# A change to a kernel

A Trainium2 kernel in Tile. Each change is traced through the code before it is run; then its result is given, and at the end why.

## The inputs

From the reference program:

~~~python
D_MODEL = 1024
BATCH = 1
SEQ = 2048
DEPTH = 2
DEC_BATCH = 1
DEC_SEQ = 64
PAST_LEN = 1024
CHUNK = 64
Q_BLOCK = 128
ROPE_THETA = 500000.0
RMS_EPS = 1e-6
NEG_INF = -1e30
N_AB_LAYERS = (DEPTH + 1) // 2
N_C_LAYERS = DEPTH // 2
A_HEADS = 8
A_NOPE = 64
A_ROPE = 32
A_QK = A_NOPE + A_ROPE
A_V = 64
A_Q_RANK = 384
A_KV_RANK = 256
A_WIDTH = A_HEADS * A_V
A_SCALE = A_QK ** -0.5
B_HEADS = 8
B_HEAD_DIM = 64
B_WIDTH = B_HEADS * B_HEAD_DIM
B_PAST_CHUNKS = 8
B_BAND = B_PAST_CHUNKS * CHUNK
B_MAX_REL = 128
B_SCALE = B_HEAD_DIM ** -0.5
C_HEADS = 16
C_KV_HEADS = 2
C_GROUP = C_HEADS // C_KV_HEADS
C_HEAD_DIM = 64
C_WIDTH = C_HEADS * C_HEAD_DIM
C_WINDOW = 128
C_PAST_CHUNKS = C_WINDOW // CHUNK
C_ROT = C_HEAD_DIM // 4
C_SCALE = C_HEAD_DIM ** -0.5
AB_SIZES = (A_Q_RANK, A_KV_RANK, A_ROPE, A_WIDTH, B_WIDTH, B_WIDTH, B_WIDTH, B_WIDTH)
AB_IN = A_Q_RANK + A_KV_RANK + A_ROPE + A_WIDTH + 4 * B_WIDTH
C_IN = 2 * C_WIDTH + 2 * C_KV_HEADS * C_HEAD_DIM
~~~

The reference program's inputs, by name, type and shape:

~~~text
x_prompt: float32 [1, 2048, 1024]
x_sample: float32 [1, 64, 1024]
cache_a_ckv: float32 [1, 1, 1024, 256]
cache_a_krope: float32 [1, 1, 1024, 32]
cache_b_k: float32 [1, 1, 512, 8, 64]
cache_b_v: float32 [1, 1, 512, 8, 64]
cache_c_k: float32 [1, 1, 128, 2, 64]
cache_c_v: float32 [1, 1, 128, 2, 64]
ab_pre_norm: float32 [1, 1024]
ab_post_norm: float32 [1, 1024]
ab_w_in: float32 [1, 1024, 3232]
ab_q_norm: float32 [1, 384]
ab_kv_norm: float32 [1, 256]
ab_w_uq: float32 [1, 384, 768]
ab_w_ukv: float32 [1, 256, 1024]
ab_rel_bias: float32 [1, 8, 257]
ab_w_out: float32 [1, 1024, 1024]
c_pre_norm: float32 [1, 1024]
c_post_norm: float32 [1, 1024]
c_w_in: float32 [1, 1024, 2304]
c_sinks: float32 [1, 16]
c_w_out: float32 [1, 1024, 1024]
~~~

## The kernel

This version passes the check below. Parts that the changes do not touch are left out, as marked.

~~~python
from contextlib import ExitStack
import concourse.bass as bass
import concourse.tile as tile
from concourse import mybir
from concourse._compat import with_exitstack
F32 = mybir.dt.float32
F32R = mybir.dt.float32r
I32 = mybir.dt.int32
AF = mybir.ActivationFunctionType
ALU = mybir.AluOpType
AX = mybir.AxisListType
PSUM = bass.MemoryType.PSUM
DRAM = bass.MemoryType.DRAM
SEQ, DS, PAST, DM = 2048, 64, 1024, 1024
T = SEQ + DS
TK = T + PAST
# ... lines 17 to 30 left out
def tok_tiles(c0, n):
    r = []
    o = 0
    while o < n:
# ... lines 35 to 39 left out
    nb = -(-w // most)
# ... lines 41 to 51 left out
def kernel_body(ctx, tc, a, o, upto=5):
    nc = tc.nc
    S = K()
    dma = nc.sync.dma_start
    def f(x):
        return x.bitcast(F32)
# ... lines 58 to 60 left out
    sG = scratch("sG", [1024, T])
    sQA = [scratch(f"sQA{i}", [512, T]) for i in range(2)]
    sQR = [scratch(f"sQR{i}", [8, 32, T]) for i in range(2)]
    sKA = [scratch(f"sKA{i}", [512, TK]) for i in range(2)]
    sKR = scratch("sKR", [128, TK])
    sVA = scratch("sVA", [8, SEQ, 128])
    sVS = scratch("sVS", [PAST + DS, 512])
    sQB = [scratch(f"sQB{i}", [512, SEQ]) for i in range(2)]
    sKB = [scratch(f"sKB{i}", [512, SEQ]) for i in range(2)]
    sVB = scratch("sVB", [8, SEQ, 128])
    sM = scratch("sM", [512, T])
    sMB = scratch("sMB", [512, T])
    sH = scratch("sH", [T, 1024])
    sKC = scratch("sKC", [128, 2, 2, T])
    sVC = scratch("sVC", [17 * 128, 256])
    sQC = [scratch(f"sQC{i}", [16, 64, T]) for i in range(2)]
    sGC = scratch("sGC", [1024, T])
# ... lines 78 to 80 left out
    qbs = const.tile([128, 4, DS], F32, name="qbs")
    kbs = const.tile([128, 4, DS], F32, name="kbs")
    vbs = const.tile([DS, 512], F32, name="vbs")
    small = ctx.enter_context(tc.tile_pool(name="small", bufs=4))
    def pools(st, side):
        def pool(name, bufs, space=None):
            if space is not None:
                return st.enter_context(tc.tile_pool(name=name, bufs=bufs, space=space, reuse_waits="tile"))
            return st.enter_context(tc.tile_pool(name=name, bufs=bufs, side=side, reuse_waits="tile"))
# ... lines 90 to 138 left out
        for t0, off, r in tok_tiles(c0, n):
# ... lines 140 to 154 left out
    def phase1():
        with ExitStack() as st:
# ... lines 157 to 166 left out
            def x_chunk(c0, n):
                return norm_chunk(px, xin, pt, lambda t0, r: a["x_prompt"][t0:t0 + r] if t0 < SEQ else a["x_sample"],
# ... lines 169 to 208 left out
            def ckv(W, X, c0, n, cT, base):
                krs = ev.tile([128, 512], F32R, name="ev")
                for t0, off, r in tok_tiles(c0, n):
# ... lines 212 to 231 left out
                    dst_c, dst_k = (o[2], o[3]) if t0 < SEQ else (o[8], o[9])
                    q0 = t0 if t0 < SEQ else 0
# ... lines 234 to 240 left out
            def cached(W):
                for half in range(2):
# ... lines 243 to 255 left out
                    dma(sKR[:, T + half * 512:T + half * 512 + 512], f(krs))
                    ukv(W, cT, 0, T + half * 512, 512)
                    for i in range(4):
                        ukv_v(W, cT, i * 128, None, 128, DS + half * 512 + i * 128)
# ... lines 260 to 304 left out
            def vb(W, X, c0, n, h0):
                for t0, off, r in tok_tiles(c0, n):
                    p = pm.tile([128, 512], F32, name="pm")
                    mm3(p[:r, :256], lambda x, k: X[:, x, k, off:off + r], lambda y, k: W[:, y, k, :], KT)
                    if t0 < SEQ:
# ... lines 310 to 312 left out
                    if SEQ - 512 <= t0 < SEQ:
                        e = ev.tile([128, 256], F32, name="ev")
                        copy(e, p[:, :256])
                        dma(o[5][t0 - SEQ + 512:t0 - SEQ + 640, h0 * 64:h0 * 64 + 256], e)
            def rows_out(p, w, row0, dst, c0):
                pass
            def fs(W, X, jj, c0, n, kind, j):
# ... lines 320 to 327 left out
                m = min(n, SEQ - c0)
# ... lines 329 to 332 left out
                if kind == "k" and c0 + n > SEQ - 512:
                    s0 = max(c0, SEQ - 512)
                    e = ev.tile([128, 512], F32, name="ev")
                    copy(e[:, :n - (s0 - c0)], p[:, s0 - c0:n])
                    for t0, off, r in tok_tiles(s0, c0 + n - s0):
# ... lines 338 to 341 left out
                        if t0 < SEQ:
                            dst = o[4][t0 - SEQ + 512:t0 - SEQ + 512 + r]
# ... lines 344 to 360 left out
            for hf in range(2):
# ... lines 362 to 370 left out
                for t0, off, r in tok_tiles(hb, HLEN[hf]):
                    ukv_v(W, cT, off, t0, r, 0 if t0 >= SEQ else None)
# ... lines 373 to 391 left out
    def phase2():
        with ExitStack() as st:
            pool = pools(st, "right")
            one, hd, qp = pool("one2", 1), pool("hd", 2), pool("qp2", 3)
            pp, ppt, ot, sc = pool("pp", 6), pool("ppt", 6), pool("ot", 2), pool("sc", 3)
            ps_s, ps_t, ps_o = pool("ps_s", 4, space=PSUM), pool("ps_t", 3, space=PSUM), pool("ps_o", 1, space=PSUM)
            KR = one.tile([128, TK], F32R, name="KR")
            mask = one.tile([128, 576], F32, name="mask")
            nc.gpsimd.memset(mask, 0.0)
            nc.gpsimd.memset(mask[0:64, 512:576], NEG)
            def load_head(h):
                H = K()
# ... lines 404 to 415 left out
                H.VS = hd.tile([128, 9, 64], F32, name="VS")
                dma(H.VS[:, 0:8], sVS[0:1024, r0:r0 + 64].rearrange("(b p) x -> p b x", p=128))
                dma(H.VS[:64, 8], sVS[1024:1088, r0:r0 + 64])
                return H
            def load_q(H, q0, n):
                Q = qp.tile([128, 3, 256], F32R, name="Q")
                r0 = H.h * 64
                for half in range(2):
                    for s in range(2):
                        dma(f(Q[half * 64:half * 64 + 64, s, :n]), sQA[half ^ s][r0:r0 + 64, q0:q0 + n])
                for qd in range(4):
                    dma(f(Q[qd * 32:qd * 32 + 32, 2, :n]), sQR[qd % 2][H.h, :, q0:q0 + n])
                return Q
            class Unit:
                def __init__(self, h, i):
# ... lines 431 to 434 left out
                    if self.sample:
                        self.r, self.k0, self.w = DS, SEQ, DS + PAST
                        self.Q, self.qo = load_q(self.H, SEQ, DS), 0
                        self.rsum = rs[:DS, 16, h % 2:h % 2 + 1]
                    else:
                        if i % 2 == 0:
                            self.H.Q = load_q(self.H, i * 128, 256)
                        self.r, self.k0, self.w = 128, 0, (i + 1) * 128
                        self.Q, self.qo = self.H.Q, (i % 2) * 128
# ... lines 444 to 448 left out
                def score(self, j):
# ... lines 450 to 452 left out
                    for x in range(3):
                        rhs = (self.H.KA if x < 2 else KR)[:, self.k0 + o0:self.k0 + o0 + n]
                        nc.tensor.matmul(s[:r, :n], self.Q[:, x, self.qo:self.qo + r], rhs, start=(x == 0), stop=(x == 2))
# ... lines 456 to 463 left out
                def exp(self, j):
                    if j == 0:
                        self.P = pp.tile([128, 2048], F32, name="P")
                        self.se = sc.tile([128, 4], F32, name="se", bufs=6) if self.nb > 1 else None
                    o0, n = self.parts[j]
                    r = self.r
                    acc = self.rsum if self.nb == 1 else self.se[:r, j:j + 1]
                    nc.scalar.activation(self.P[:r, o0:o0 + n], self.s.pop(j)[:r, :n], AF.Exp, bias=self.m[:r, 6:7],
                                         accum_out=acc)
# ... lines 473 to 479 left out
                def turn(self, b0):
                    i, e = self.i, self.i % 2
                    if e == 0:
                        self.H.PT[b0] = ppt.tile([128, 2, 4, 256], F32R, name="PT")
                    elif b0 not in self.H.PT:
                        self.H.PT[b0] = ppt.tile([128, 2, 4, 256], F32R, name="PT")
                        nc.gpsimd.memset(f(self.H.PT[b0][:, :, 0, 0:128]), 0.0)
                    PT = self.H.PT[b0]
# ... lines 488 to 493 left out
                    def low():
# ... lines 495 to 499 left out
                    if e == 1:
                        self.H.PT.pop(b0)
                    return low
            avq, late, extra = [], [], []
            accs = {}
            def av(task):
                h, i, b0, cnt, PT = task
                H = heads[h]
                if b0 == 0 and i % 4 == 1:
                    accs[h] = ps_o.tile([128, 2, 256], F32, name="acc")
                acc = accs[h]
                for b in range(cnt):
                    for x in range(2):
                        nc.tensor.matmul(acc[:, (i // 2) % 2], H.V[:, b0 + b], PT[:, x, b], start=(b0 + b == 0 and x == 0),
                                         stop=(b0 + b == i and x == 1))
                if b0 + cnt == i + 1 and i % 4 == 3:
                    OT = state[h // 2][0]
                    orow = slice((h % 2) * 64, (h % 2) * 64 + 64)
                    def evac():
                        tbm = sc.tile([64, 512], F32, name="tbm", bufs=2)
                        copy(tbm, acc[64:128].rearrange("p a q -> p (a q)"))
                        nc.vector.tensor_tensor(OT[orow, (i - 3) * 128:(i + 1) * 128],
                                                acc[0:64].rearrange("p a q -> p (a q)"), tbm, op=ALU.add)
                    late.append(evac)
            def sample_av(H, P):
                PT = ppt.tile([128, 9, DS], F32, name="PT")
                for b0, nb in ((0, 8), (8, 1)):
                    t = ps_t.tile([128, 8, DS], F32, name="t")
                    kk = 128 if nb == 8 else 64
                    for b in range(nb):
                        nc.tensor.transpose(t[:kk, b], P[:DS, (b0 + b) * 128:(b0 + b) * 128 + kk], ident[:DS, :DS])
                    copy(PT[:kk, b0:b0 + nb], t[:kk, :nb])
                acc = ps_o.tile([128, 2, 256], F32, name="acc")
                for b in range(9):
                    kk = 128 if b < 8 else 64
                    nc.tensor.matmul(acc[:64, 0, :DS], H.VS[:kk, b], PT[:kk, b], start=(b == 0), stop=(b == 8))
                return acc
            def finish(hp, OT, rs):
                ri = sc.tile([128, 17, 2], F32, name="ri", bufs=2)
                def piece(b0):
# ... lines 540 to 542 left out
                    c0, c1 = b0 * 128, min(T, (b0 + nb) * 128)
                    G = ot.tile([128, 512], F32, name="G")
                    dma(G[:, :c1 - c0], sG[hp * 128:hp * 128 + 128, c0:c1])
# ... lines 546 to 552 left out
                    nc.gpsimd.tensor_tensor(OT[:, c0:c1], OT[:, c0:c1], G[:, :c1 - c0], op=ALU.mult)
# ... lines 554 to 560 left out
            def open_step(st_):
                h, blocks = st_
                if blocks[0] == 0:
                    if h == 0:
                        heads[0] = load_head(0)
                    if h % 2 == 0:
                        state[h // 2] = (ot.tile([128, T], F32, name="OT"), sc.tile([128, 17, 2], F32, name="rsum", bufs=2))
# ... lines 568 to 570 left out
                return [Unit(h, i) for i in blocks]
            cur = open_step(steps[0])
            with tc.manual_schedule(engines={mybir.EngineType.PE, mybir.EngineType.DVE, mybir.EngineType.Activation}):
                for u in cur:
                    for j in range(u.nb):
                        u.score(j)
                for n in range(len(steps)):
                    nxt = open_step(steps[n + 1]) if n + 1 < len(steps) else []
                    for u in cur:
                        for j in range(u.nb):
                            u.exp(j)
                        u.sums()
                    pend, late = late, []
                    S_ = [(u, j) for u in nxt for j in range(u.nb)]
                    T_ = [(u, b0) for u in cur for b0 in u.groups()]
# ... lines 586 to 588 left out
                    while js < ns or jt < nt:
                        if js < ns and (jt >= nt or js - LEAD < (jt * ns) / max(nt, 1)):
                            S_[js][0].score(S_[js][1])
                            js += 1
                            if lows:
                                lows.pop(0)()
# ... lines 595 to 598 left out
                        else:
                            if len(lows) >= 3:
                                lows.pop(0)()
# ... lines 602 to 605 left out
                    if extra:
                        extra.pop(0)()
                    if cur[0].sample:
                        while avq:
                            av(avq.pop(0))
                        for fn in late:
                            fn()
                        late = []
                        h = cur[0].h
                        a_s = sample_av(cur[0].H, cur[0].P)
                        OT = state[h // 2][0]
                        late.append(lambda h=h, OT=OT, a_s=a_s: copy(OT[(h % 2) * 64:(h % 2) * 64 + 64, SEQ:T], a_s[:64, 0, :DS]))
                        if h % 2 == 1:
                            extra += finish(h // 2, *state[h // 2])
                    else:
                        keep = 0 if cur[0].i % 2 == 0 and len(cur) == 1 else AV_KEEP
                        while len(avq) > keep:
                            av(avq.pop(0))
                    cur = nxt
                for fn in late + extra:
                    fn()
    def load_wout(J, W, wk, src):
        sv = src.rearrange("(k p) c -> p k c", p=128)
        for k in range(KT):
            R = wk.tile([128, DM], F32, name="z", bufs=2)
            dma(R, sv[:, k])
            yield
            copy(W[:, 0, k], R)
            nc.gpsimd.tensor_tensor(W[:, 1, k], R, W[:, 0, k], op=ALU.subtract)
            if k % 2:
                yield
        J.loaded = True
    def out_proj(bank, wk, M, W, r, res, g_post):
# ... lines 639 to 641 left out
        for c in range(2):
            cs = slice(c * 512, c * 512 + 512)
            p = bank()
            for k in range(KT):
# ... lines 646 to 648 left out
                yield 1
            copy(z[:r, cs], p[:r])
            nc.scalar.activation(sq[:r], z[:r, cs], AF.Square, accum_out=ss[:r, c:c + 1])
        def tail():
            nc.gpsimd.tensor_tensor(ss[:r, 0:1], ss[:r, 0:1], ss[:r, 1:2], op=ALU.add)
            y = rstd_of(ss[:r, 0:1], r, DM, nc.gpsimd)
            yield
            yield
            for c in range(2):
                cs = slice(c * 512, c * 512 + 512)
                nc.vector.scalar_tensor_tensor(z[:r, cs], z[:r, cs], y, g_post[:r, cs], op0=ALU.mult, op1=ALU.mult)
                yield
            nc.gpsimd.tensor_tensor(res[:r], z[:r], res[:r], op=ALU.add)
            yield
        return tail()
    def projections(J, wk, W, g_post, put):
        while True:
            if not J.ready or not J.loaded:
                yield 0
                continue
            MM, x, t0, r = J.ready.pop(0)
            tail = yield from out_proj(J.bank, wk, MM, W, r, x, g_post)
            def store(tail=tail, t0=t0, r=r, x=x):
                yield from tail
                put(t0, r, x)
            J.tails.add(store())
            J.done += 1
    def jobs(banks):
        J = K()
        J.loaded, J.ready, J.made, J.done, J.banks, J.n, J.credit = False, [], 0, 0, banks, 0, 0.0
        J.side, J.tails, J.load, J.samp = Fill(), Fill(), Fill(), Fill()
        def bank():
            p, n = J.banks[J.n % len(J.banks)]
            J.n += 1
            return p.tile([128, 512], F32, name=n)
        def pump(rate):
            J.credit += rate
            while J.credit > 0:
                next(J.proj)
                J.credit -= 1
        def rest():
            J.load.pump(1)
            (J.side if J.side.q else J.samp).pump(1)
            J.tails.pump(1)
        J.bank, J.pump, J.rest = bank, pump, rest
        return J
    class Fill:
        def __init__(self):
            self.q = []
        def add(self, g):
            self.q.append(g)
        def pump(self, n):
            while n > 0 and self.q:
                try:
                    next(self.q[0])
                    n -= 1
                except StopIteration:
                    self.q.pop(0)
        def drain(self):
            self.pump(10 ** 9)
    ORDERED = {mybir.EngineType.PE, mybir.EngineType.DVE, mybir.EngineType.Activation}
    def phase3():
        with ExitStack() as st:
            pool = pools(st, "left")
            hd, one, ppt, pp = pool("hd3", 2), pool("one3", 1), pool("ppt3", 1), pool("pp3", 3)
# ... lines 714 to 718 left out
            bias = one.tile([128, 8, 640], F32, name="bias")
            def build_bias():
                E = scratch("sE", [8, 768])
                e8 = pp.tile([128, 640], F32, name="P")
# ... lines 723 to 729 left out
                for h in range(8):
                    b = pp.tile([128, 640], F32, name="P")
# ... lines 732 to 740 left out
            for i in range(NPT):
                PT = ppt.tile([128, 2, 6, 256], F32R, name=f"PT{i}")
# ... lines 743 to 746 left out
            def load_head(quad, h):
                H = K()
# ... lines 749 to 752 left out
                H.Q = hd.tile([128, 2, 512], F32R, name="Q")
                H.K = hd.tile([128, 1024], F32R, name="K")
                H.V = hd.tile([128, 8, 128], F32R, name="V")
                for half in range(2):
                    for s in range(2):
                        dma(f(H.Q[half * 64:half * 64 + 64, s]), sQB[half ^ s][r0:r0 + 64, q0:q0 + 512])
# ... lines 759 to 761 left out
            class Unit:
# ... lines 763 to 778 left out
                def score(self):
# ... lines 780 to 785 left out
                    for c in range(nb):
                        for x in range(2):
                            nc.tensor.matmul(s[:, c, :n], H.Q[:, x, q:q + 128], H.K[:, k0 + c * n:k0 + c * n + n],
# ... lines 789 to 793 left out
                def exp(self):
                    nb, n = self.nb, self.n
                    self.P = pp.tile([128, 640], F32, name="P")
                    nc.scalar.activation(self.P[:, :self.w].rearrange("p (c n) -> p c n", c=nb), self.s[:, :nb, :n], AF.Exp,
                                         bias=self.m[:, 1:2], accum_out=self.rsum)
# ... lines 799 to 801 left out
                def turn(self, g):
# ... lines 803 to 807 left out
                    PT = self.PT = self.H.PT
# ... lines 809 to 815 left out
                def av(self, half):
                    nblk, off = self.nblk, self.off
                    if half == 0 and self.j == 1:
                        accs[self.quad, self.h] = ps_o.tile([128, 2, 256], F32, name="acc")
                    acc = accs[self.quad, self.h][:, self.j // 2]
                    for b in range(half * (nblk // 2), nblk // 2 if half == 0 else nblk):
                        for x in range(2):
                            nc.tensor.matmul(acc, self.H.V[:, self.base - self.H.b0 + b], self.PT[:, x, off + b],
                                             start=(b == 0 and x == 0), stop=(b == nblk - 1 and x == 1))
                def out(self):
                    OT, rs = OTs[self.quad, self.h // 2]
                    acc = accs.pop((self.quad, self.h))
                    h = self.h
                    tbm = sc.tile([64, 512], F32, name="tbm", bufs=2)
                    copy(tbm, acc[64:128].rearrange("p a q -> p (a q)"))
                    nc.vector.tensor_tensor(OT[(h % 2) * 64:(h % 2) * 64 + 64], acc[0:64].rearrange("p a q -> p (a q)"), tbm,
                                            op=ALU.add)
                    if h % 2 == 1:
                        J.side.add(finish(h // 2, OT, rs, self.quad * 512, 512, [self.quad * 4 + d for d in range(4)], h == 7))
            def finish(hp, OT, rs, t0, n, blocks, last=False):
# ... lines 836 to 838 left out
                G = ot.tile([128, 512], F32, name="G")
                dma(G[:, :n], sG[512 + hp * 128:640 + hp * 128, t0:t0 + n])
                rb = sc.tile([128, 4, 2, 64], F32, name="rb", bufs=1)
                nc.gpsimd.tensor_copy(rb[:, :nb], ri[:, :nb, :, None].to_broadcast([128, nb, 2, 64]))
                yield
                yield
# ... lines 845 to 848 left out
                nc.gpsimd.tensor_tensor(OT[:, :n], OT[:, :n], G[:, :n], op=ALU.mult)
                dma(sMB[hp * 128:hp * 128 + 128, t0:t0 + n], OT[:, :n])
                if last:
                    for d in range(0, n, 128):
                        J.load.add(token_tile(t0 + d, min(128, n - d)))
            def token_tile(t0, r):
# ... lines 855 to 858 left out
                dma(x[:r], a["x_prompt"][t0:t0 + r] if t0 < SEQ else a["x_sample"])
                yield
                yield
                while J.made - J.done >= 2:
                    yield
# ... lines 864 to 867 left out
                yield
                yield
                J.ready.append((MM, x, t0, r))
            def sample():
                rs = sc.tile([128, 1, 2], F32, name="rss", bufs=2)
                nc.gpsimd.memset(rs, 1.0)
                for hp in range(4):
                    KS = hd.tile([128, 576], F32, name="KS", bufs=1)
# ... lines 876 to 878 left out
                    VS = kc[:, 1].rearrange("p (b c) -> p b c", b=4)
                    dma(VS, a["cache_b_v"][:, hp * 128:hp * 128 + 128].rearrange("(b p) c -> p b c", p=128))
                    yield
# ... lines 882 to 884 left out
                    copy(KS[:, 0:512], t.rearrange("p b c -> p (b c)"))
                    nc.gpsimd.tensor_copy(KS[:, 512:576], kbs[:, hp])
                    OT = ot.tile([128, DS], F32, name="OTs", bufs=1)
                    for hh in range(2):
                        h = 2 * hp + hh
                        hr = slice(hh * 64, hh * 64 + 64)
                        yield
                        s = ps_s.tile([128, 2, 512], F32, name="s")
                        for c in range(2):
                            nc.tensor.matmul(s[:64, c, :288], qbs[hr, hp], KS[hr, c * 288:c * 288 + 288], start=True, stop=True)
# ... lines 895 to 899 left out
                        P = pp.tile([128, 640], F32, name="P")
                        nc.scalar.activation(P[:64, :576].rearrange("p (c n) -> p c n", c=2), s[:64, :, :288], AF.Exp,
                                             bias=m[:64, 1:2], accum_out=rs[:64, 0, hh:hh + 1])
                        yield
# ... lines 904 to 907 left out
                        PT = sc.tile([128, 5, 64], F32, name="PTs", bufs=1)
                        copy(PT[:, 0:4], t[:, 0:4])
                        copy(PT[:64, 4], t[:64, 4])
                        yield
                        acc = ps_t.tile([128, 512], F32, name="t")
                        for b in range(5):
                            V = VS[:, b, hr] if b < 4 else vbs[:, h * 64:h * 64 + 64]
                            nc.tensor.matmul(acc[:64, :64], V, PT[:128 if b < 4 else 64, b], start=(b == 0), stop=(b == 4))
                        copy(OT[hr, :64], acc[:64, :64])
                    yield
                    J.side.add(finish(hp, OT, rs, SEQ, DS, [0], hp == 3))
            units = [(quad, h, j) for quad in range(4) for h in range(8) for j in range(4)]
            heads, OTs, accs = {}, {}, {}
            cur = Unit(*units[0])
# ... lines 922 to 924 left out
            with tc.manual_schedule(engines=ORDERED):
                build_bias()
                cur.score()
                cur.exp()
                J.samp.add(sample())
                J.load.add(load_wout(J, W, wk, a["ab_w_out"]))
                avs, late = [], None
                for n, u in enumerate(units):
                    nxt = Unit(*units[n + 1]) if n + 1 < len(units) else None
                    if nxt:
                        nxt.score()
                    lows, gs = [], cur.groups()
                    if late:
                        late()
                        late = None
                    for q in range(2):
                        J.pump(RATE3 / 3)
                        if q < len(gs):
                            lows.append(cur.turn(gs[q]))
                    if avs:
                        v, half = avs.pop(0)
                        v.av(half)
                        if half and v.j == 3:
                            late = v.out
                    J.pump(RATE3 / 3)
                    for fn in lows:
                        fn()
                    if nxt:
                        nxt.exp()
                    if cur.j % 2 == 1:
                        avs += [(cur, 0), (cur, 1)]
                    J.rest()
                    cur = nxt
                for v, half in avs:
                    v.av(half)
                v.out()
                J.banks += [(ps_t, "t"), (ps_o, "acc")]
                while J.done < 17:
                    J.rest()
                    J.pump(4)
                J.side.drain()
                J.tails.drain()
    def phase4():
        with ExitStack() as st:
# ... lines 969 to 986 left out
            def kv(W, X, c0, n):
                for t0, off, r in tok_tiles(c0, n):
# ... lines 989 to 1009 left out
                    dma(sVC[t0:t0 + r], f(v2[:r]).rearrange("p g a d -> p (g a d)"))
                    k2 = ev.tile([128, 2, 2, 128], F32R, name="k2", bufs=2)
                    k_stack(kt, r, k2, 0)
                    dma(sKC[:, :, :, t0:t0 + r], f(k2[:, :, :, :r]))
                    if t0 >= SEQ - 128:
                        vo = ev.tile([128, 128], F32, name="vo", bufs=2)
                        copy(vo[:r], p[:r, 128:256])
                        for dk, src in ((0, kt[:r, :, 0]), (1, vo[:r])):
                            dst = o[6 + dk] if t0 < SEQ else o[12 + dk][64:128]
# ... lines 1019 to 1021 left out
            def cached():
# ... lines 1023 to 1025 left out
                k_stack(kt, 128, S.KCS, 0)
# ... lines 1027 to 1029 left out
                copy(S.VCS[:, :, 0], pv)
                nc.vector.tensor_tensor(S.VCS[:, :, 1], pv, S.VCS[:, :, 0], op=ALU.subtract)
# ... lines 1032 to 1039 left out
            for hf in range(2):
                for col, specs in pieces:
                    w = 256 if specs == ["kv"] else 128 * len(specs)
                    W = load_w(pw, raw, w_in[:, col:col + w], KT, w, SLOT)
                    for ci, (c0, n) in enumerate(HALVES[hf]):
# ... lines 1045 to 1051 left out
                        for jj, j in enumerate(specs):
# ... lines 1053 to 1055 left out
                            if j >= 8:
                                e = ev.tile([128, 512], F32, name="ev")
                                nc.scalar.activation(e[:, :n], p[:, :n], AF.Silu)
                                dma(sGC[(j - 8) * 128:(j - 7) * 128, c0:c0 + n], e[:, :n])
                            elif j >= 2:
# ... lines 1061 to 1064 left out
                                for x, q in ((0, hi), (1, lo)):
                                    dma(sQC[x][:, 8 * j:8 * j + 8, c0:c0 + n], f(q[:, :n]))
                            elif j == 1:
# ... lines 1068 to 1071 left out
                                nc.vector.tensor_mul(t[0][:, :n], x1[:, :n], cs[:, 0, :n])
                                nc.vector.tensor_mul(t[1][:, :n], x2[:, :n], cs[:, 1, :n])
                                nc.vector.tensor_mul(t[2][:, :n], x2[:, :n], cs[:, 0, :n])
                                nc.vector.tensor_mul(t[3][:, :n], x1[:, :n], cs[:, 1, :n])
                                for i, op in ((0, ALU.subtract), (1, ALU.add)):
                                    u, v = t[2 * i], t[2 * i + 1]
                                    nc.gpsimd.tensor_tensor(u[:, :n], u[:, :n], v[:, :n], op=op)
                                    hi = ev.tile([128, 512], F32R, name="ev")
                                    copy(hi[:, :n], u[:, :n])
                                    lo = ev.tile([128, 512], F32R, name="ev")
                                    nc.gpsimd.tensor_tensor(lo[:, :n], u[:, :n], hi[:, :n], op=ALU.subtract)
                                    for x, q in ((0, hi), (1, lo)):
                                        dma(sQC[x][:, 8 * i:8 * i + 8, c0:c0 + n], f(q[:, :n]))
                        if specs[-1] == 15 and hf == 0:
                            build(HALVES[1][ci])
    def phase5():
        with ExitStack() as st:
            pool = pools(st, "left")
            qp, one, pp, ppt = pool("qp5", 2), pool("one5", 1), pool("pp5", 3), pool("ppt5", 4)
            ot, sc, wo, wk = pool("ot5", 2), pool("sc5", 3), pool("wo5", 1), pool("wk5", 1)
            ps_s, ps_t = pool("ps_s5", 2, space=PSUM), pool("ps_t5", 2, space=PSUM)
            ps_o, ps_p = pool("ps_o5", 1, space=PSUM), pool("ps_p5", 1, space=PSUM)
            J = jobs([(ps_p, "proj")])
            J.open = 0
            mask = one.tile([128, 256], F32, name="mask")
            nc.gpsimd.memset(mask, 0.0)
            nc.gpsimd.memset(mask[0:64, 192:256], NEG)
            nc.gpsimd.memset(mask[64:128, 0:64], NEG)
            zero = one.tile([128, 1], F32, name="zero")
            nc.gpsimd.memset(zero, 0.0)
            sink = row_bcast(one, a["c_sinks"], 16, "sink")
            nsink = one.tile([128, 16], F32, name="nsink")
            nc.vector.tensor_scalar(nsink, sink, -1.0, None, op0=ALU.mult)
            ssink = one.tile([128, 8], F32, name="ssink")
            nssink = one.tile([128, 8], F32, name="nssink")
            for e in range(2):
                nc.vector.tensor_copy(ssink[e * 64:e * 64 + 64], sink[e * 64:e * 64 + 64].rearrange("p (j e) -> p j e", e=2)[:, :, e])
            nc.vector.tensor_scalar(nssink, ssink, -1.0, None, op0=ALU.mult)
            class Soft:
# ... lines 1111 to 1124 left out
                def exp(self, cs):
                    m, w = self.m, self.w
                    if cs[0] == 0:
                        self.P = pp.tile([128, 4, 256], F32, name="P")
                    for c in cs:
                        nc.scalar.activation(self.P[:, c, :w], self.s[:, c, :w], AF.Exp, bias=m[:, 1, c:c + 1],
                                             accum_out=m[:, 0, c:c + 1])
                    if cs[-1] == 3:
                        nc.scalar.activation(m[:, 2], m[:, 2], AF.Exp)
                        nc.gpsimd.tensor_tensor(self.rsum, m[:, 0], m[:, 2], op=ALU.add)
                def turn(self, k0, kk):
# ... lines 1136 to 1138 left out
                    PT = ppt.tile([128, 2, 512], F32R, name="PT")
                    copy(PT[:kk, 0], t[:kk])
                    return PT, lambda: lo_of(PT[:kk, 1], t[:kk], PT[:kk, 0])
            def values(acc, PT, V, kk, first, last):
                for x in range(2):
                    nc.tensor.matmul(acc, V, PT[:kk, x], start=(first and x == 0), stop=(last and x == 1))
            def gate(OT, ri, G, t0, r):
# ... lines 1146 to 1156 left out
                yield
                for g in range(2):
# ... lines 1159 to 1163 left out
                    if r == 128:
                        nc.vector.tensor_tensor(OT[:, js], OT[:, js], tv, op=ALU.mult)
                    else:
                        for e in range(2):
                            er = slice(e * 64, e * 64 + 64)
                            nc.vector.tensor_tensor(OT[er, js, :r], OT[er, js, :r], tv[er, :, er], op=ALU.mult)
                    yield
                nc.gpsimd.tensor_tensor(OT[:, :, :r], OT[:, :, :r], G[:, :, :r], op=ALU.mult)
                while J.made - J.done >= 2:
                    yield
                J.made += 1
                MM = ot.tile([128, 2, KT, 128], F32R, name="MM", bufs=2)
                yield
                copy(MM[:, 0, :, :r], OT[:, :, :r])
                nc.gpsimd.tensor_tensor(MM[:, 1, :, :r], OT[:, :, :r], MM[:, 0, :, :r], op=ALU.subtract)
                J.open -= r == 128
                yield
                J.ready.append((MM, x, t0, r))
            def load(t0, r):
                Q = qp.tile([128, 16, 128], F32R, name="Q")
                Qv = Q.rearrange("p h t -> p (h t)")[:, :16 * r].rearrange("p (h t) -> p h t", h=16)
                for x in range(2):
                    dma(f(Qv[x * 64:x * 64 + 64]), sQC[x][:, :, t0:t0 + r].rearrange("h d t -> d h t"))
                G = qp.tile([128, 8, 128], F32, name="G", bufs=2)
                dma(G[:, :, :r], sGC[:, t0:t0 + r].rearrange("(j p) t -> p j t", p=128))
                return Q, G
            class Block:
                def __init__(self, i):
                    self.i = i
                    self.lo = max(0, i - 1)
                    self.nb = i - self.lo + 1
                    self.w = self.nb * 128
                    self.KC = qp.tile([128, 2, 2, 256], F32R, name="KC")
                    dma(f(self.KC[:, :, :, :self.w]), sKC[:, :, :, self.lo * 128:i * 128 + 128])
                    self.Q, self.G = load(i * 128, 128)
                    self.VC = qp.tile([128, 2, 2, 128], F32R, name="VC")
                    dma(f(self.VC[:, :self.nb]).rearrange("p b g x -> p b (g x)"),
                        sVC[self.lo * 128:i * 128 + 128].rearrange("(b p) x -> p b x", p=128))
                    while J.open >= 2:
                        J.rest()
                        J.pump(1)
                    J.open += 1
                    self.OT = ot.tile([128, 8, 128], F32, name="OT", bufs=2)
                    self.rs = sc.tile([128, 2, 2, 4], F32, name="rsum", bufs=2)
            class Unit(Soft):
                def __init__(self, i, g, e):
                    if (g, e) == (0, 0):
                        blocks[i] = Block(i)
                    self.B, self.g, self.e = blocks[i], g, e
                    self.tasks = []
                def start(self):
                    B, g, e, w = self.B, self.g, self.e, self.B.w
                    hs = slice(g * 8 + e, g * 8 + 8, 2)
                    self.score(lambda c: B.Q[:, g * 8 + 2 * c + e], [(w, [B.KC[:, g, x, :w] for x in range(2)])],
                               mask[:, 256 - w:256], w, sink[:, hs], nsink[:, hs], B.rs[:, g, e])
                def av(self):
                    acc = self.acc = ps_o.tile([128, 512], F32, name="acc")
                    for b, PT in enumerate(self.tasks):
                        values(acc, PT, self.B.VC[:, b, self.g], 128, b == 0, b == self.B.nb - 1)
                def out(self):
                    B, g, e = self.B, self.g, self.e
                    tbm = sc.tile([64, 512], F32, name="tbm", bufs=2)
                    copy(tbm, self.acc[64:128])
                    nc.vector.tensor_tensor(B.OT[e * 64:e * 64 + 64, g * 4:g * 4 + 4].rearrange("p j q -> p (j q)"),
                                            self.acc[0:64], tbm, op=ALU.add)
                    if (g, e) == (1, 1):
                        ri = sc.tile([128, 2, 2, 4], F32, name="ri", bufs=2)
                        nc.vector.reciprocal(ri, B.rs)
                        J.side.add(gate(B.OT, ri, B.G, B.i * 128, 128))
            def sample():
                Q, G = load(SEQ, DS)
                KC = qp.tile([128, 2, 2, 256], F32R, name="KC")
                dma(f(KC[:, :, :, :DS]), sKC[:, :, :, SEQ:T])
                VC = qp.tile([128, 2, 2, 128], F32R, name="VC")
                dma(f(VC[:DS, 0]).rearrange("p g x -> p (g x)"), sVC[SEQ:T])
                QS = Q.rearrange("p h t -> p (h t)")[:, :16 * DS].rearrange("p (h t) -> p h t", h=16)
                OT = ot.tile([128, 8, DS], F32, name="OTs", bufs=1)
                rs = sc.tile([128, 2, 4], F32, name="rss", bufs=1)
                yield
                for g in range(2):
                    u = Soft()
                    u.score(lambda c: QS[:, g * 8 + 2 * c:g * 8 + 2 * c + 2].rearrange("p h q -> p (h q)"),
                            [(128, [S.KCS[:, g, x] for x in range(2)]), (64, [KC[:, g, x, :DS] for x in range(2)])],
                            zero.to_broadcast([128, 192]), 192, ssink[:, g * 4:g * 4 + 4], nssink[:, g * 4:g * 4 + 4], rs[:, g])
                    u.exp([0, 1, 2, 3])
                    yield
                    PT0, low = u.turn(0, 128)
                    low()
                    PT1, low = u.turn(128, 64)
                    low()
                    yield
                    acc = ps_t.tile([128, 512], F32, name="t")
                    values(acc, PT0, S.VCS[:, g].rearrange("p a d -> p (a d)"), 128, True, False)
                    values(acc, PT1, VC[:64, 0, g], 64, False, True)
                    tbm = sc.tile([64, 512], F32, name="tbm", bufs=2)
                    copy(tbm, acc[64:128])
                    av = acc[0:64].rearrange("p (j e q) -> p j e q", e=2, q=64)
                    tv = tbm.rearrange("p (j e q) -> p j e q", e=2, q=64)
                    for e in range(2):
                        nc.vector.tensor_tensor(OT[e * 64:e * 64 + 64, g * 4:g * 4 + 4], av[:, :, e], tv[:, :, e], op=ALU.add)
                    yield
                ri = sc.tile([128, 2, 4], F32, name="ris", bufs=1)
                nc.vector.reciprocal(ri, rs)
                J.side.add(gate(OT, ri, G, SEQ, DS))
            units = [(i, g, e) for i in range(16) for g in range(2) for e in range(2)]
            blocks = {}
            cur = Unit(*units[0])
            W = wo.tile([128, 2, KT, DM], F32R, name="Wo")
# ... lines 1272 to 1304 stand in the diff
                    J.pump(4)
                J.side.drain()
                J.tails.drain()
    phase1()
    if upto >= 2:
        phase2()
    if upto >= 3:
        phase3()
    if upto >= 4:
        keep = ctx.enter_context(tc.tile_pool(name="keep", bufs=1, side="right", reuse_waits="tile"))
        S.KCS = keep.tile([128, 2, 2, 128], F32R, name="KCS")
        S.VCS = keep.tile([128, 2, 2, 64], F32R, name="VCS")
        phase4()
    if upto >= 5:
        phase5()
    elif upto == 3:
        dma(o[0], sH[0:SEQ])
        dma(o[1], sH[SEQ:T])
# ... lines 1323 to 1330 left out
def _rope_tables(np):
    pos = np.concatenate([np.arange(SEQ), PAST + np.arange(DS)]).astype(np.float32)
# ... lines 1333 to 1338 left out
    pad = np.zeros((2, 17 * 128 - T, 16), np.float32)
    kr = np.concatenate([ca, pad], 1).reshape(2, 17, 128, 16).transpose(2, 1, 0, 3)
    pad = np.zeros((2, 17 * 128 - T, 8), np.float32)
# ... lines 1342 to 1345 left out
def arrange(np, inputs):
    x = {k: np.asarray(v) for k, v in inputs.items()}
    a = {}
    a["x_prompt"] = x["x_prompt"].reshape(SEQ, DM)
    a["x_sample"] = x["x_sample"].reshape(DS, DM)
# ... lines 1351 to 1393 left out
~~~

## The check

Each version is built for the chip and then run in the instruction-level simulator with its race detector on. The run must end, and the outputs must be finite and agree with the reference within bounds. A version can fail by a data race, a semaphore race, a deadlock, NaN or inf, wrong values, a read of memory that it has not written, or a refusal by the build. The simulator fills memory that was never written with NaN and refuses most reads of bytes that still belong to an earlier tile. Tile gives a tile its slot at its first write; tiles of one tag take their slots in the order in which the code first writes them, while other ready work may be reordered; a deadlock over slots is found when the kernel is built.

## Change 1, to the kernel above

~~~diff
--- before.py
+++ after.py
@@ -1272,33 +1272,36 @@
             g_post = row_bcast(wo, a["c_post_norm"], DM, "g_post")
             J.proj = projections(J, wk, W, g_post, lambda t0, r, x: dma(o[0][t0:t0 + r] if t0 < SEQ else o[1], x[:r]))
             with tc.manual_schedule(engines=ORDERED):
-                cur.start()
-                cur.exp([0, 1, 2, 3])
+                us = {0: cur, 1: Unit(*units[1])}
+                us[0].start()
+                us[0].exp([0, 1, 2, 3])
+                us[1].start()
                 J.load.add(load_wout(J, W, wk, a["c_w_out"]))
                 J.load.add(sample())
                 late = None
-                for n in range(len(units)):
-                    nxt = Unit(*units[n + 1]) if n + 1 < len(units) else None
+                for n in range(len(units) + 1):
+                    cur, prv, nxt = us.get(n), us.get(n - 1), us.get(n + 1)
                     if nxt:
-                        nxt.start()
-                    if late:
-                        late()
+                        nxt.exp([0, 1, 2, 3])
+                    if n + 2 < len(units):
+                        us[n + 2] = Unit(*units[n + 2])
+                        us[n + 2].start()
                     for b in range(2):
-                        if b < cur.B.nb:
+                        low = None
+                        if cur and b < cur.B.nb:
                             PT, low = cur.turn(b * 128, 128)
                             cur.tasks.append(PT)
                         J.pump(RATE5 / 2)
-                        if b < cur.B.nb:
+                        if low:
                             low()
-                        if nxt:
-                            nxt.exp([0, 1] if b == 0 else [2, 3])
-                    cur.av()
-                    late = cur.out
+                        if b == 0 and prv:
+                            prv.av()
+                    if prv:
+                        prv.out()
+                        us.pop(n - 1)
                     if not J.loaded:
                         J.load.pump(1)
                     J.rest()
-                    cur = nxt
-                late()
                 J.banks += [(ps_t, "t"), (ps_o, "acc")]
                 while J.done < 17:
                     J.rest()
~~~

### Trace

1. Hunks, in order.
- Prologue: `us = {0: cur, 1: Unit(*units[1])}` replaces the single `cur`. Unit 0 is scored and exponentiated, and unit 1 is scored. Tags touched include the score PSUM tile in `ps_s5`, and `P`.
- Loop bound: `range(len(units) + 1)`, so n runs 0 to 64, with `cur, prv, nxt` taken from `us`.
- `nxt.exp([0, 1, 2, 3])` moves to the top. `us[n + 2] = Unit(...)` and its `start()` follow, so `Block(i)` (tags KC, Q, G, VC, OT, rsum) is built one iteration earlier.
- `prv.av()` and `prv.out()` move after the turn of `cur`: av of unit u now falls in iteration u+1 (accumulator in `ps_o5`, reads VC).
- The calls of `late` go away, the final `late()` included. The load pump and `J.rest()` stay.

2. Loop ends. n=0: cur=0, prv=None, nxt=1; unit 1 exp, unit 2 start. n=62: nxt=63, no new unit. n=63: cur=63, prv=62, nxt=None. n=64: cur=None, prv=63, whose av and out run under `if b == 0 and prv`. `low` is reset to None per b, so no stale closure is called. `us.pop(n - 1)` drops only finished units. All 64 units receive start, exp, turn, av and out.

3. Are two score slots enough? At n, exp of n+1 is issued before start of n+2, so start(n+2) uses the slot that exp(n) released one iteration earlier. A sample score issued at a rest takes the slot that exp(n+1) freed. ACT has that exp ahead of the sample's exp, so this closes at `nxt.exp([0, 1, 2, 3])` preceding the `Unit(...)` line.

4. PT in `ppt5` has 4 slots. Unit n's two PTs are written at n and read by av at n+1. At n=5, turn b=0 writes one new PT with two outstanding, then `prv.av()` reads the old two, then b=1 writes another. With a sample's two PTs at a rest, two outstanding plus two makes 4. The next unit's first PT needs one released; the sample's values are one load pump after its turn, so the sample's PTs could still be held, with cur's two, when the next turn writes PT on DVE or ACT. That is a question of where the pumps fall. A more definite place comes first, in the VC tag.

5. VC slots. `qp5` has bufs 2, and `self.VC = qp.tile([128, 2, 2, 128], F32R, name="VC")` in Block and `VC = qp.tile([128, 2, 2, 128], F32R, name="VC")` in `sample` share the tag. Block i's VC is last read by av of unit 4i+3, now at n = 4i+4. So block 0's VC is released at n=4, block 1's at n=8. Which tile comes third and which fourth depends on when `sample` begins.

6. Load pumps. `load_wout` with KT=8 (MM copies from an OT of 8 groups) yields once after each DMA and once after each odd k: 12 yields. Call 13 sets `J.loaded = True`, raises StopIteration, and the same `pump` goes on to the first step of `sample`, since n is not decremented in the except branch. While not loaded, each iteration makes two calls: `J.load.pump(1)` and the one in `J.rest()`. Iterations 0 to 5 make 12 calls. Block 1 is built at n=2 with `J.open` equal to 1, so its while loop makes none.

7. At n=6, `Unit(*units[8])` builds Block(2). It writes KC, Q, G and VC first and only then reaches `while J.open >= 2`. `J.open` is 2 here unless gate(0) has reached `J.open -= r == 128`. `prv.out()` for unit 3 adds gate(0) at n=4. J.side is pumped once at n=4 and once at n=5. The printed part of gate has four yields before the decrement: the first one, one per g, and one after the MM tile. Two pumps cannot reach it, whatever the left-out lines 1146 to 1156 hold. The while loop therefore runs.

8. First `J.rest()` in that loop: load call 13, sample step one, which allocates and loads Q, G, KC, VC. Code order of the VC tag is now block 0, block 1, block 2, sample. In the old loop Block(2) was built at the top of n=7, and call 13 fell at the bottom of n=6, so the order was block 0, block 1, sample, block 2. The change swaps the last two.

9. Next calls. Call 14: sample score and exp for g=0. Call 15: the two turns. With no further yields in gate, gate(0)'s third, fourth and fifth pumps fall on these three rests and the loop ends. Call 16 comes at the rest that ends n=6, or inside the while loop if gate is longer. It issues `values(acc, PT1, VC[:64, 0, g], 64, False, True)`, reading the sample's VC.

10. Slots: block 2's VC takes block 0's slot, released by av(3) at n=4. The sample's VC must wait for block 1's slot or block 2's. Block 1's is released by av(6) and av(7), at n=7 and n=8 (`values(acc, PT, self.B.VC[:, b, self.g], ...)`). Block 2's is released only by av(11), at n=12. Both lie later on TensorE than the n=6 `values`.

11. Can TensorE issue av(7) first? The region is `tc.manual_schedule(engines=ORDERED)`, and ORDERED contains PE, so PE keeps code order. The Trainium skill's TensorE page also says matmuls start and complete in program order, with only weight loads pulled ahead. So `values` waits for the DMA into the sample's VC, that DMA waits for a slot held until av(7), and av(7) stands behind `values`. Reordering DMA issue gives no exit, because tiles of a tag are written in code order and block 2's is ahead.

12. Do the sample's other tags stall before that? Q and KC take block 1's slots, last read by start(7) at n=5, already ahead on PE. G is read only by gate, off PE. Those are open; VC is the cycle.

13. Forecast. The arithmetic of units and closures holds, and the score slots hold. PT pressure in step 4 remains possible but comes later than or beside the cycle. The VC cycle is fixed by the pump counts and appears on any schedule that keeps PE order, so the build should report a slot deadlock before any run.

Verdict before the run: it deadlocks (chance of passing: 4 in 100).

### Result

The version deadlocked.

~~~text
DeadlockException: Deadlock detected!
Tile x_27144 (needed by I-27145, InstDMACopy from kernel.py::1147) is waiting for a slot of tag 'x' (without tag= or offset=, a tile's tag is its name) of pool 'wk5' (bufs=2); all of that tag's slots are held by x_26606, x_26977.
Tile VC_26694 (needed by I-26695, InstDMACopy from kernel.py::1238) is waiting for a slot of tag 'VC' (without tag= or offset=, a tile's tag is its name) of pool 'qp5' (bufs=2); all of that tag's slots are held by VC_26472, VC_26685.
Tile KC_27067 (needed by I-27068, InstDMACopy from kernel.py::1197) is waiting for a slot of tag 'KC' (without tag= or offset=, a tile's tag is its name) of pool 'qp5' (bufs=2); all of that tag's slots are held by KC_26678, KC_26692.
Tile Q_27069 (needed by I-27070, InstDMACopy from kernel.py::1186) is waiting for a slot of tag 'Q' (without tag= or offset=, a tile's tag is its name) of pool 'qp5' (bufs=2); all of that tag's slots are held by Q_26680, Q_26687.
Tile G_26690 (needed by I-26691, InstDMACopy from kernel.py::1188) is waiting for a slot of tag 'G' (without tag= or offset=, a tile's tag is its name) of pool 'qp5' (bufs=2); all of that tag's slots are held by G_26470, G_26683.
If the tiles on a line above must be live at the same time, raise bufs= for their tag or give some of them another tag.
  line 1394, in kernel: nc, feed = build(arrange(np, inputs))
  line 1388, in build: with tile.TileContext(nc, schedule_with_timeline_sim=TLS) as tc:
~~~

## Trying a fix

Steps 8 to 11 found it: VC_26694 is the sample's tile, held out by blocks 1 and 2 (VC_26472, VC_26685). The sample must claim VC before Block(2), as in the old order; one earlier load call supplies that. Step 4's PT pressure is mended too.

~~~diff
--- before.py
+++ after.py
@@ -1252,5 +1252,4 @@
                     PT1, low = u.turn(128, 64)
                     low()
-                    yield
                     acc = ps_t.tile([128, 512], F32, name="t")
                     values(acc, PT0, S.VCS[:, g].rearrange("p a d -> p (a d)"), 128, True, False)
@@ -1279,4 +1278,5 @@
                 J.load.add(load_wout(J, W, wk, a["c_w_out"]))
                 J.load.add(sample())
+                J.load.pump(1)
                 late = None
                 for n in range(len(units) + 1):
~~~

Call 13 now ends n=5, so the sample's VC takes block 0's slot, released by av(3) at n=4, and its G takes block 0's, released by gate(0). Block 2's VC is needed only at av(8), after av(7). Without the yield, the sample's two PTs are read before another turn, so four slots suffice. `ps_t5` must recycle within that step, which the preceding copies and lows allow. The remaining risk is a hidden yield or tile in gate. Chance of passing: 82 in 100.

The patched version passed the check.

The run confirms the patch, though not on a chip: no slot deadlock is left and the outputs agree. It cures the fault by starting `sample` before `Block(2)`, and keeps the whole change. It gives up the break between the sample's turns and its `values`, where other work could be issued. The order still rests on the count of load calls. Neither hunk was tested alone, so the PT hunk is not proven necessary. What the try says of `ps_t5` rests on lines that are not printed: 1136 to 1138 in `turn`, and the body of `lo_of`. Claiming VC before `Block(2)` is one way, not the only one: the message also names more slots or another tag.

## Why change 1 failed

Tiles of one tag get slots in the order of their first writes, and PE keeps the code's order; so where PE reads both tiles, as with VC, the slot must come free by a reader issued ahead of the new tile's own reader. In the starting kernel the sample's VC came before block 2's and took block 0's slot, freed at n=3. The G, KC, Q and x lines likely follow from the blocked PE; the message does not name the cycle.

On a chip. The build stops while the instructions are being ordered, so no program exists and nothing reaches a chip.

The trace in hindsight. The forecast was right. Steps 6 to 11 decided it.

Step 3 is false for n=6: "start(n+2) uses the slot that exp(n) released". Step 9's call 14 puts the sample's score before start(8), so the sample takes unit 6's slot and start(8) takes unit 7's; exp(7) is already issued, so no stall follows.

Step 12 is false where it calls G open: the sample's G does wait, as the message shows, but `values` does not read it. Step 4 gives each unit two PTs, but units 0 to 3 have one, since `self.nb` is 1 in block 0; its count at n=5 holds. Step 4's PT doubt is not settled by the message; the patched version drops the `yield` between the sample's turns and `values`, and no run tested that alone. Step 7 counted only printed gate yields, which suffice. Step 2 is false in one detail: only `prv.av()` stands under `if b == 0 and prv`, while `prv.out()` stands under `if prv:` after the b loop; its count of units still holds.

To carry over. When a software pipeline is deepened, recount where a side generator that shares a tag with the blocks first writes relative to each block, including pumps inside a block's constructor. Where one engine in manual order has both readers, check that the reader which frees the generator's slot is issued before the generator's own reader.
